# A change to a kernel

A Trainium2 kernel in raw Bass. Each change is traced through the code before it is run; then its result is given, and at the end why.

## The inputs

From the reference program:

~~~python
D_MODEL = 1024
BATCH = 1
SEQ = 512
DEPTH = 2
CTX_LEN = 256
GRID_W = 64
HEAD_DIM = 64
A_HEADS = 6
A_KV_HEADS = 2
B_HEADS = 6
B_KV_HEADS = 2
C_GROUPS = 4
C_GROUP_DIM = 64
A_Q = A_HEADS * HEAD_DIM
A_KV = A_KV_HEADS * HEAD_DIM
B_Q = B_HEADS * HEAD_DIM
B_KV = B_KV_HEADS * HEAD_DIM
C_WIDTH = C_GROUPS * C_GROUP_DIM
MIX_WIDTH = A_Q + B_Q + C_WIDTH
D_IN = A_Q + 2 * A_KV + B_Q + 2 * B_KV + C_WIDTH
WINDOW = 128
BLOCK = 128
D_FF = 2816
ROPE_THETA = 10000.0
NORM_EPS = 1e-6
N_MOD = 9
NEG_INF = -1e30
kernel_name = "hybrid_window_axial_fourier_macaron_dit"
_drawn_inputs = setup_inputs
def setup_inputs(seed: int = 0) -> dict:
    key = jax.random.key(seed)
    ks = jax.random.split(key, 24)
    f32 = jnp.float32
    nrm = lambda k, shape, s: jax.random.normal(k, shape, f32) * s
    gain = lambda k, shape: 1.0 + 0.02 * jax.random.normal(k, shape, f32)
    D, L = DEPTH, D_MODEL
    return {
        'x': nrm(ks[0], (BATCH, SEQ, D_MODEL), 1.0),
        'c': nrm(ks[1], (BATCH, D_MODEL), 1.0),
        'ctx': nrm(ks[2], (BATCH, CTX_LEN, D_MODEL), 1.0),
        'c_ctx': nrm(ks[3], (D_MODEL,), 1.0),
        'w_ada': nrm(ks[4], (D, L, N_MOD * L), 0.5 * L ** -0.5),
        'b_ada': nrm(ks[5], (D, N_MOD * L), 0.01),
        'g_ffn1': gain(ks[6], (D, L)),
        'g_mix': gain(ks[7], (D, L)),
        'g_ffn2': gain(ks[8], (D, L)),
        'w_in': nrm(ks[9], (D, L, D_IN), L ** -0.5),
        'g_qn': gain(ks[10], (D, HEAD_DIM)),
        'g_kn': gain(ks[11], (D, HEAD_DIM)),
        'sink': nrm(ks[12], (D, A_HEADS), 0.5),
        'w_four': nrm(ks[13], (D, C_GROUPS, C_GROUP_DIM, C_GROUP_DIM), C_GROUP_DIM ** -0.5),
        'w_out': nrm(ks[14], (D, MIX_WIDTH, L), MIX_WIDTH ** -0.5),
        'w1_gate': nrm(ks[15], (D, L, D_FF), L ** -0.5),
        'w1_up': nrm(ks[16], (D, L, D_FF), L ** -0.5),
        'w1_down': nrm(ks[17], (D, D_FF, L), D_FF ** -0.5),
        'w2_gate': nrm(ks[18], (D, L, D_FF), L ** -0.5),
        'w2_up': nrm(ks[19], (D, L, D_FF), L ** -0.5),
        'w2_down': nrm(ks[20], (D, D_FF, L), D_FF ** -0.5),
        'g_final': gain(ks[21], (L,)),
    }
def setup_inputs(seed=0):
    import zlib
    import numpy as np
    out = dict(_drawn_inputs(seed))
    spreads = {}
    factors = {'ctx': 2.857,
     'b_ada': 5.073,
     'g_ffn1': 8.0,
     'g_mix': 8.0,
     'g_ffn2': 8.0,
     'g_qn': 8.0,
     'g_kn': 8.0,
     'sink': 8.0,
     'g_final': 2.748}
    for name, (base, spread) in spreads.items():
        noise = np.random.default_rng([zlib.crc32(name.encode()), seed]).standard_normal(out[name].shape)
        drawn = base * np.exp(spread * noise) if base else spread * noise
        out[name] = __import__('jax').numpy.asarray(drawn.astype(out[name].dtype))
    for name, factor in factors.items():
        out[name] = (out[name] * factor).astype(out[name].dtype)
    return out
~~~

## The kernel

This version passes the check below. Parts that the changes do not touch are left out, as marked.

~~~python
from contextlib import ExitStack
import numpy as np
import concourse.bass as bass
from concourse import mybir
F32 = mybir.dt.float32
F32R = mybir.dt.float32r
BF16 = mybir.dt.bfloat16
ALU = mybir.AluOpType
ACT = mybir.ActivationFunctionType
AX = mybir.AxisListType
P = 128
D_MODEL, SEQ, CTX, DEPTH, D_FF = 1024, 512, 256, 2, 2816
GRID_W, HD, N_MOD = 64, 64, 9
NORM_EPS, NEG_INF, ROPE_THETA = 1e-6, -1e30, 10000.0
TOK = SEQ + CTX
KD = D_MODEL // P
NF = D_FF // P
BOUNDS = (0, 5, 9, 13, 17, 22)
GROUPS = len(BOUNDS) - 1
ROOM = 5
PLAIN = 2
W_IN_TILES, W_OUT_TILES = 12, 8
PIECE = 4 * P
WHOLE_TILE = ((0, 4), (4, 8))
PIECES, RAWS, AHEAD = 5, 7, 4
SCALE = float(HD) ** -0.5
ADA_COLS = 384
FIRST_UNITS = 4
UC = ADA_COLS // P
FIRST_TILES = FIRST_UNITS * UC
EARLY = 2 * KD - FIRST_TILES
HALF = KD // 2
MODC = N_MOD * KD
MOD_TILES = DEPTH * MODC
KB, QB, KA, QA, VA, VB, UF = 0, (1, 2, 3), 4, (5, 6, 7), 8, 9, (10, 11)
# ... lines 36 to 39 left out
def spans(width):
    return [(0, SEQ), (SEQ, TOK)] if width == TOK else [(0, SEQ)]
def halves(width):
    return [(0, SEQ, 0, 0), (SEQ, TOK, SEQ, 1)] if width == TOK else [(0, SEQ // 2, 0, 0), (SEQ // 2, SEQ, SEQ, 0)]
WHOLE = KD - 2
SQ_STEPS, ACC_STEPS, X_STEPS = WHOLE + 4, WHOLE + 2, 2 * KD
class Plan:
    def __init__(self):
        self.stages, self.raws, self.pieces = [], [], []
        resid = pairs = scores = mixed = 0
# ... lines 50 to 56 left out
        for layer in range(DEPTH):
            last = layer == DEPTH - 1
            for kind in ("ffn1", "mix", "ffn2"):
# ... lines 60 to 106 left out
                resid += GROUPS * KD
        self.last_raw = len(self.raws)
        self.ada, nxt = {}, FIRST_TILES + EARLY
        for n, end in ((0, MODC - KD), (2, MODC - KD + 40), (3, MOD_TILES)):
            for unit in self.stages[n]["units"]:
                if nxt < end and unit[0] >= (3 if len(unit) == 1 else 0) and unit[0] < (NF - 1 if len(unit) == 1 else GROUPS - 1):
                    self.ada[(n, *unit)] = nxt
# ... lines 114 to 119 stand in the diff
def score_tiles(layer):
    blocks = 6 if layer < DEPTH - 1 else 4
    return [(b, kv, q, g) for b in range(2) for kv in range(2) for q in range(blocks) for g in range(3)]
def turned_from(i, nb):
    return (i % 2) * (3 * SEQ - nb * P)
# ... lines 125 to 128 left out
def build(nc, x_t, ctx_t, c_cols, c_rows, w_first, w_turned, b_ada, gains, g_final, qk_gain, sink, w_in, w_four, w_out,
          w_gu, w_down, rope, dft_chan, dft_lat, dft_ctx, out):
    plan = Plan()
    stages = plan.stages
    ctx = ExitStack()
    with ctx:
        sem_of = {}
        def sem(name):
            sem_of[name] = ctx.enter_context(nc.semaphore(name))
            return sem_of[name]
        at = [nc.sbuf_base + 31 & ~31]
        def sb(name, shape, dt=F32, offset=None):
            size = int(np.prod(shape[1:])) * (2 if dt == BF16 else 4)
            if offset is None:
                offset = at[0]
                at[0] += size + 31 & ~31
            return nc.alloc_sbuf_tensor_at(name, shape, dt, offset=offset)
# ... lines 146 to 157 left out
        modv = sb("modv", [P, 2, DEPTH * MODC])
# ... lines 159 to 178 left out
        work = at[0]
# ... lines 180 to 184 left out
        act_hi = sb("act_hi", [P, ROOM, TOK], F32R, work + 36864)
        act_lo = sb("act_lo", [P, ROOM, TOK], F32R, work + 52224)
        t1_ctx = sb("t1_ctx", [P, KD, CTX], F32, work + 59392)
        t1_lat = sb("t1_lat", [P, KD, SEQ], F32, work + 67584)
        ada_tile = sb("ada_tile", [P, 2, D_MODEL], F32, work + 67584)
        cond_row = sb("cond_row", [P, 2, D_MODEL], F32, work + 75776)
# ... lines 191 to 196 left out
        assert room >= 92160, room
# ... lines 198 to 203 stand in the diff
        qkh = sb("qkh", [P, 2, TOK], F32R, work + 12288)
# ... lines 205 to 223 left out
        corr = acc[:].rearrange("p (s n) -> p s n", s=2)
# ... lines 225 to 234 stand in the diff
        acc_first = [sem("acc_first_x"), sem("acc_first_ctx")]
        w_loaded = [sem(f"w_loaded{i}") for i in range(RAWS)]
        whi_ready, wlo_ready, piece_used = sem("whi_ready"), sem("wlo_ready"), sem("piece_used")
        s_done, traw_done, thi_done, tlo_done = sem("s_done"), sem("traw_done"), sem("thi_done"), sem("tlo_done")
        copy_done, comb_done, step_ready = sem("copy_done"), sem("comb_done"), sem("step_ready")
        consts_ready = sem("consts_ready")
        cond_ready, qkg_ready = sem("cond_ready"), sem("qkg_ready")
        ada_first_loaded = [sem(f"ada_first_loaded{i}") for i in range(4)]
# ... lines 243 to 249 stand in the diff
        silu_done, prod_done, ahi_done, alo_done = sem("silu_done"), sem("prod_done"), sem("ahi_done"), sem("alo_done")
        resid_done, sq_done, acc_done, ssq_ready = sem("resid_done"), sem("sq_done"), sem("acc_done"), sem("ssq_ready")
# ... lines 252 to 255 left out
        t1_ready, mod_done, x_ready = sem("t1_ready"), sem("mod_done"), sem("x_ready")
# ... lines 257 to 289 left out
        def down_ring(g, d):
            return (1 - pair_ring(BOUNDS[g + 1] - 1) + d) % 2
# ... lines 292 to 295 left out
        def t_parts(s):
            parts = [(t1_lat[:], 0, 0, SEQ)]
            return parts + [(t1_ctx[:], 1, SEQ, TOK)] if s["width"] == TOK else parts
# ... lines 299 to 307 left out
        def t_before(n):
            return sum(len(t_parts(s)) for s in stages[:n] if s["kind"] != "mix")
# ... lines 310 to 315 left out
        def _(sp):
            sp.dma_start(cond[:], c_cols).then_inc(const_loaded, 16)
            sp.dma_start(bias_ada[:], b_ada).then_inc(const_loaded, 16)
            def source(kind, *at):
# ... lines 320 to 322 left out
                if kind == "down":
                    w, d, a, b = at
                    return w_down[w, d][:, a * P:b * P]
                layer, j, half = at
# ... lines 327 to 339 stand in the diff
            def load_first(u):
                sp.dma_start(ada_first[u][:], w_first[u]).then_inc(ada_first_loaded[u], 16)
            load_first(0)
            sp.dma_start(cond_row[:], c_rows).then_inc(rows_loaded, 16)
            load_ada(FIRST_TILES)
            load_ada(FIRST_TILES + 1)
            load_first(1)
            load_early(FIRST_TILES + 2)
# ... lines 348 to 355 left out
            for s in stages:
                layer, n = s["layer"], s["n"]
                if s["kind"] == "mix":
# ... lines 359 to 371 left out
                    def load_stack(z):
# ... lines 373 to 380 left out
                        rows = slice(kv * HD, kv * HD + HD)
                        for half in range(2):
                            part = slice(half * HD, half * HD + HD)
# ... lines 384 to 404 left out
                for unit in s["units"]:
                    if len(unit) == 2:
                        load_w(s["down_raw"][unit], len(plan.parts(unit[0])))
                    elif n > 0 or unit[0] > 0:
                        load_w(s["raw_of"][unit[0]], 4)
                    if unit == (3,) and n in plan.first_ada:
# ... lines 411 to 416 stand in the diff
                for d in range(KD):
# ... lines 418 to 424 stand in the diff
                a11, a21, a22, a12 = range(s["raw_of"][i], s["raw_of"][i] + 4)
                k, q = s["mixed"] + i - PLAIN, s["pair"][i]
                loaded(a21)
                loaded(a22)
                if k > 0:
                    pool.wait_ge(wlo_ready, previous_sums(k) + 2)
                pool.tensor_tensor(s_one[:], raw[:, a21 % RAWS], raw[:, a22 % RAWS], ALU.add).then_inc(s_done, 1)
                loaded(a11)
                pool.wait_ge(s_done, 4 * k + 1)
                if k > 0:
                    pool.wait_ge(wlo_ready, previous_sums(k) + 3)
                pool.tensor_tensor(s_two[:], s_one[:], raw[:, a11 % RAWS], ALU.subtract).then_inc(s_done, 1)
                pool.tensor_tensor(raw[:, a21 % RAWS], raw[:, a11 % RAWS], raw[:, a21 % RAWS], ALU.subtract).then_inc(s_done, 1)
                return k, q, a11, a12
            def last_sum(k, q, a11, a12):
                loaded(a12)
                pool.wait_ge(s_done, 4 * k + 3)
# ... lines 442 to 475 stand in the diff
                    last_sum(*pending)
                if g == GROUPS - 1 and d < KD - 1:
                    sum_squares(n + 1, s["out_width"], [d])
        @block.gpsimd
        def _(pool):
# ... lines 481 to 494 left out
            pool.affine_select(out=band_mask[:, 0], in_=band_mask[:, 0], compare_op=ALU.is_ge, fill=NEG_INF,
                               base=0, pattern=[[1, P]], channel_multiplier=-1)
            pool.affine_select(out=band_mask[:, 1], in_=band_mask[:, 1], compare_op=ALU.is_ge, fill=NEG_INF,
                               base=0, pattern=[[-1, P]], channel_multiplier=1).then_inc(consts_ready, 1)
            def sum_squares(n, width, ds=range(KD - 1)):
                for d in ds:
                    for p, (a, b) in enumerate([(0, width)] if d < WHOLE else [(a, b) for a, b, _, _ in halves(width)]):
# ... lines 502 to 504 left out
                            pool.tensor_copy(acc[:, a:b], sq[:, 0, a:b]).then_inc(acc_done, 1)
# ... lines 506 to 516 stand in the diff
                pool.wait_ge(sq_first[1], d + 1)
                pool.wait_ge(acc_first[1], d - 1)
                pool.tensor_tensor(acc[:, SEQ:TOK], acc[:, SEQ:TOK], sq_ctx[:, d], ALU.add).then_inc(acc_first[1], 1)
            for s in stages:
                layer, n, ow = s["layer"], s["n"], s["out_width"]
                if s["kind"] == "mix":
                    pool.wait_ge(x_ready, X_STEPS * (n + 1))
# ... lines 524 to 548 left out
                    for i, (b, kv, q, g) in enumerate(s["tiles"]):
# ... lines 550 to 554 left out
                        pool.tensor_scalar(prob[:, i % P_RING, lo:TOK], prob[:, i % P_RING, lo:TOK], row_inv[:, i % 8:i % 8 + 1], None,
                                           ALU.mult).then_inc(scaled_pool, 1)
# ... lines 557 to 559 left out
                    for k in range(len(s["tiles"]) // 3 - 3, len(s["tiles"]) // 3):
                        split_out(k, len(s["tiles"]))
# ... lines 562 to 568 stand in the diff
            act.preload_act_table(ACT.Sqrt)
            def round_qk(q):
# ... lines 571 to 574 left out
                act.activation(qkh[:, q % 2, 0:width], roped[:, q % 2, 0:width], ACT.Copy).then_inc(qhi_done, 1)
# ... lines 576 to 616 left out
        def act_fourier(act, layer, between):
            for blk in (0, 2, 4):
                act.wait_ge(f1_done, 6 * layer + blk + 1)
                act.activation(v1[:, blk].rearrange("p c n -> p (c n)"), bank[0][:, 0:4 * P], ACT.Copy).then_inc(v1_even, 1)
            for c in range(2):
# ... lines 622 to 626 left out
                act.activation(fodd[:, c, 0:wo], odd[:, 0:wo], ACT.Copy).then_inc(fodd_done, 1)
                if c == 0:
                    round_fourier(act, layer, 0)
        def round_fourier(act, layer, c):
# ... lines 631 to 637 stand in the diff
            shift = MODC * layer + (6 if s["kind"] == "ffn2" else 0) * KD
            def ahead(q):
                if q + AHEAD < end:
                    split_hi(q + AHEAD)
            def plain_silu(i):
                act.wait_ge(piece_used, s["pair"][i] + 2)
                act.wait_ge(alo_done, p0 + i)
                act.activation(c1[:, 0:width], ring[0][:, 0:width], ACT.Silu).then_inc(silu_done, 1)
            def round_product(i):
                act.wait_ge(prod_done, p0 + i + 1)
                act.activation(act_hi[:, at_of(i), 0:width], c1[:, 0:width], ACT.Copy).then_inc(ahi_done, 1)
# ... lines 649 to 655 stand in the diff
                        act.wait_ge(piece_used, s["pair"][PLAIN])
                        dst = xh[:, 0:HALF, a:b].rearrange("p k (b e q) -> p k b e q", e=2, q=P)[:, :, :, 1]
                    else:
                        dst = th[:, x, :, a // 2:b // 2].rearrange("p k (b q) -> p k b q", q=P)
                    if x in (0, 3):
                        act.activation(dst, src, ACT.Copy).then_inc(thi_done, 1)
# ... lines 662 to 685 left out
            for unit in s["units"][PLAIN:]:
                if len(unit) == 2:
# ... lines 688 to 700 stand in the diff
                i = unit[0]
                k, q = s["mixed"] + i - PLAIN, s["pair"][i]
                a_bank, b_bank, c_bank = pair_banks(i, w2)
                ahead(q)
                if open_pair is not None:
                    round_product(open_pair)
                open_pair = i
                if i == PLAIN:
                    round_turned(3)
                act.wait_ge(piece_used, q + 1)
                if k > 0:
                    act.wait_ge(comb_done, 3 * k)
                act.activation(m1[:, 0:w2], a_bank, ACT.Copy).then_inc(copy_done, 1)
                ahead(q + 1)
                act.wait_ge(piece_used, q + 2)
                act.activation(m5[:, 0:w2], c_bank, ACT.Copy).then_inc(copy_done, 1)
# ... lines 717 to 732 stand in the diff
                for q in range(first, first + count):
                    r, cols, sums = plan.pieces[q]
                    if sums is None:
                        act.wait_ge(w_loaded[r % RAWS], 16 * (r // RAWS + 1))
                    else:
                        act.wait_ge(s_done, sums)
                    if q >= PIECES:
# ... lines 740 to 757 stand in the diff
                act.activation(sq[:, d % 2, a:b], h[:, d, a:b], ACT.Square).then_inc(sq_done, 1)
            def std(n, width, p):
                a, b, o, _ = halves(width)[p]
                act.wait_ge(ssq_ready, 2 * n + p + 1)
                act.activation(rms[:, a // P:b // P], side[:, o:o + (b - a) // P], ACT.Sqrt, bias=eps[:],
                               scale=1.0 / D_MODEL).then_inc(std_done, 1)
# ... lines 764 to 771 left out
            def norm(n, width, layer, stage, resid=None):
# ... lines 773 to 791 left out
                for p, (a, b, _, c) in enumerate(halves(width)):
                    for d in range(KD):
                        if p == 0 and d == 3:
                            late_square(KD - 1)
                            split_hi(stages[n]["first"] + 2, 2)
# ... lines 797 to 799 left out
                        act.wait_ge(t1_ready, X_STEPS * n + KD * p + d + 1)
                        col = MODC * layer + 3 * KD * stage + d
                        t1 = t1_lat[:, d, a:b] if b <= SEQ else t1_ctx[:, d]
# ... lines 803 to 815 stand in the diff
                if u >= 2:
# ... lines 817 to 827 stand in the diff
                if d >= 2:
                    act.wait_ge(acc_first[0], d - 1)
                act.activation(sq_lat[:, d % 2], h[:, d, 0:SEQ], ACT.Square).then_inc(sq_first[0], 1)
                if d == HALF + 1:
                    read_row(3)
            split_hi(0, 2)
# ... lines 834 to 839 left out
            def square_after(s, before, n, d, ow):
# ... lines 841 to 846 left out
            for s in stages:
                layer, n, width, ow = s["layer"], s["n"], s["width"], s["out_width"]
                if s["kind"] == "mix":
                    act_w_in(act, s, split_hi)
                    tiles = s["tiles"]
                    for i in range(len(tiles) + LAG + 6):
# ... lines 853 to 857 left out
                        if 0 <= j < len(tiles):
                            b, kv, q, g = tiles[j]
                            sj, tr = s["scores"] + j, (s["scores"] + j) // 3
                            nb = len(key_blocks(b, q)) + 2
# ... lines 862 to 876 left out
                        if i < len(tiles):
# ... lines 878 to 886 left out
                            act.activation(prob[:, i % P_RING, lo:TOK], ring[i % 2][:, lo:TOK], ACT.Exp,
                                           bias=neg_max[:, i % 4:i % 4 + 1],
                                           accum_out=row_sum[:, i % 4:i % 4 + 1]).then_inc(exp_done, 1)
                    act.preload_act_table(ACT.Sqrt)
                    for d in range(W_OUT_TILES):
                        if 0 < d < KD - 1:
                            split_hi(s["tile"][W_IN_TILES + d + 1], 2)
# ... lines 894 to 900 stand in the diff
                    norm(n + 1, nx["width"], nx["layer"], 1 if nx["kind"] == "mix" else 0, before)
                else:
                    norm(n + 1, SEQ, None, None, before)
        def dve_w_in(dve, s, split_lo):
            layer = s["layer"]
            e0, q0 = W_IN_TILES * layer, 8 * layer
# ... lines 907 to 1025 left out
        def dve_ffn(dve, s, split_lo, ada_slot, ada_slot_end, ada_bias, one_gate, residual, early_residual):
# ... lines 1027 to 1084 left out
            for unit in s["units"][PLAIN:]:
# ... lines 1086 to 1132 left out
                dve.tensor_tensor(c1_odd, in_blocks(c_bank), in_blocks(u2[:, 0:w2]), ALU.add).then_inc(comb_done, 1)
                ahead(q + 6)
                product_odd(i)
                ada_slot_end((n, *unit))
        @block.vector
        def _(dve):
            def split_lo(first, count=1):
                for q in range(first, first + count):
                    r, cols, sums = plan.pieces[q]
                    src = raw[:, r % RAWS] if r is not None else (s_one if sums % 4 == 1 else s_two)[:]
# ... lines 1143 to 1153 stand in the diff
                dve.tensor_tensor(modv[:, :, a:b], modv[:, :, a:b],
                                  bias_ada[:, a:b].rearrange("p (o n) -> p o n", o=1).broadcast_to([P, 2, b - a]), ALU.add).then_inc(ada_biased, 1)
            def ada_slot(key):
                i = plan.ada.get(key)
                if i is not None:
# ... lines 1159 to 1165 stand in the diff
                    ada_bias(i - KD, i)
            def gates(n, layer, stage):
                if n > 0:
                    dve.wait_ge(resid_done, stages[n]["resid"])
# ... lines 1170 to 1172 left out
            def one_gate(n, layer, stage, d):
                col = MODC * layer + (3 * stage + 2) * KD + d
                dve.wait_ge(ada_lat_done, col - FIRST_TILES + 1)
                dve.wait_ge(ada_ctx_done, col - FIRST_TILES + 1)
# ... lines 1177 to 1182 left out
            def norm(n, width, layer, stage, before=None):
# ... lines 1184 to 1215 left out
                for p, (a, b, o, c) in enumerate(halves(width)):
                    base = X_STEPS * n + KD * p
                    dve.wait_ge(rstd_spread[p], n + 1)
                    for d in range(KD + 1):
# ... lines 1220 to 1225 left out
                        if d < KD:
                            t1 = t1_lat[:, d, a:b] if b <= SEQ else t1_ctx[:, d]
                            dve.scalar_tensor_tensor(out=t1, in0=h[:, d, a:b], scalar=vec_scale[:, c, d:d + 1],
                                                     in1=side[:, o:o + b - a], op0=ALU.mult, op1=ALU.mult).then_inc(t1_ready, 1)
                        if d >= 1:
# ... lines 1231 to 1233 left out
                            t1 = t1_lat[:, e, a:b] if b <= SEQ else t1_ctx[:, e]
# ... lines 1235 to 1247 left out
            def late_residual(before, d):
# ... lines 1249 to 1251 left out
                dve.scalar_tensor_tensor(out=h[:, d, a:b], in0=ring[out_ring(before, d)][:, o:o + b - a], scalar=vec_gate[:, c, d:d + 1],
                                         in1=h[:, d, a:b], op0=ALU.mult, op1=ALU.add).then_inc(resid_done, 1)
# ... lines 1254 to 1260 left out
            dve.wait_ge(const_loaded, 16 * 2)
            dve.wait_ge(cond_ready, 1)
# ... lines 1263 to 1272 stand in the diff
            dve.wait_ge(more_loaded, 16 * 5)
            dve.wait_ge(first_turned, FIRST_UNITS)
            for c in range(2):
                dve.tensor_tensor(modv[:, c, 0:FIRST_UNITS * UC], ring[1][:, 0:2 * FIRST_UNITS * UC].rearrange("p (m c) -> p c m", c=2)[:, c],
# ... lines 1277 to 1279 left out
            for s in stages:
# ... lines 1281 to 1300 left out
        def pe_mixer(pe, s, product, product_pair, last_products):
# ... lines 1302 to 1304 left out
            e0 = W_IN_TILES * layer
# ... lines 1306 to 1472 left out
            for d in range(2, WHOLE):
# ... lines 1474 to 1480 stand in the diff
            of_t = lambda y, x, k: y[:, x, k, 0:w2].rearrange("p (b q) -> p b q", q=P)
            def block_product(bank, q, moving, start):
                pe.wait_ge(wlo_ready, q + 1)
                out = bank.rearrange("p (b q) -> p b q", q=P)
                for k in range(HALF):
                    w_h, w_l = (w[:, q % PIECES, k * P:(k + 1) * P] for w in (whi, wlo))
                    x_h, x_l = moving(k)
                    for m, (w, x) in enumerate(((w_h, x_h), (w_h, x_l), (w_l, x_h))):
                        last = pe.matmul(out, w, x, start=(start and k == 0 and m == 0), stop=(k == HALF - 1 and m == 2),
                                         skip_group_check=not start)
                last.then_inc(piece_used, 1)
# ... lines 1492 to 1495 left out
            def seven_products(i):
# ... lines 1497 to 1517 left out
                if g > 0 and place == 0:
                    pe.wait_ge(resid_done, s["resid"] + KD * g)
                block_product(b_bank, q + 3, x_block(HALF, 0), True)
                if i == PLAIN:
                    pe.wait_ge(tlo_done, done + 3 * turned)
                pe.wait_ge(copy_done, 3 * k + 3)
                block_product(a_bank, q + 4, t_block(2), False)
                block_product(c_bank, q + 5, x_block(HALF, 1), False)
                if i == PLAIN:
# ... lines 1527 to 1532 stand in the diff
            product(ring[0], q, WHOLE_TILE, xh, xl, width)
            pe.wait_ge(prod_done, p0 + 1)
            product(ring[1], q + 2, WHOLE_TILE, xh, xl, width)
# ... lines 1536 to 1553 stand in the diff
            def product(out, q, parts, xs_hi, xs_lo, width, k_wait=None):
                for j, (k0, k1) in enumerate(parts):
                    pe.wait_ge(wlo_ready, q + j + 1)
                    for k in range(k0, k1):
                        if k_wait:
                            k_wait(k)
                        w_h, w_l = (w[:, (q + j) % PIECES, (k - k0) * P:(k - k0 + 1) * P] for w in (whi, wlo))
                        for m, (w, x) in enumerate(((w_h, xs_hi), (w_h, xs_lo), (w_l, xs_hi))):
                            for a, b in spans(width)[::1 if (3 * k + m) % 2 == 0 else -1]:
                                last = pe.matmul(out[:, a:b], w, x[:, k, a:b], start=(k == 0 and m == 0),
                                                 stop=(k == parts[-1][1] - 1 and m == 2))
                    last.then_inc(piece_used, 1)
            def part_product(k, out, q, parts, xs_hi, xs_lo, part):
                a, b, o, _ = part
                j, k0 = [(j, p[0]) for j, p in enumerate(parts) if p[0] <= k < p[1]][0]
                w_h, w_l = (w[:, (q + j) % PIECES, (k - k0) * P:(k - k0 + 1) * P] for w in (whi, wlo))
                for m, (w, x) in enumerate(((w_h, xs_hi), (w_h, xs_lo), (w_l, xs_hi))):
                    last = pe.matmul(out[:, o:o + b - a], w, x[:, k, a:b], start=(k == 0 and m == 0), stop=(k == parts[-1][1] - 1 and m == 2))
                return last
            def last_products(s, at_q, parts, xs_hi, xs_lo, at):
                n, width, nk = s["n"] + 1, s["out_width"], parts[-1][1]
# ... lines 1575 to 1662 left out
            for s in stages:
# ... lines 1664 to 1670 stand in the diff
def columns_of_w_in():
    a_q, a_k, a_v, b_q, b_k, b_v, u = 0, 384, 512, 640, 1024, 1152, 1280
    head = lambda base, i: list(range(base + i * HD, base + (i + 1) * HD))
    run = lambda base: list(range(base, base + P))
    pairs = lambda base: [head(base, g) + head(base, g + 3) for g in range(3)]
    tiles = [run(b_k)] + pairs(b_q) + [run(a_k)] + pairs(a_q) + [run(a_v), run(b_v), run(u), run(u + P)]
    return [i for tile in tiles for i in tile]
def rows_of_w_out():
    head = lambda base, i: list(range(base + i * HD, base + (i + 1) * HD))
    rows = [i for base in (0, 384) for g in range(3) for i in head(base, g) + head(base, g + 3)]
# ... lines 1681 to 1711 left out
    down = np.stack([a[f"w{i}_down"].reshape(DEPTH, NF, P, KD, P).transpose(0, 3, 2, 1, 4) for i in (1, 2)], 1)
    rope, chan, lat, ctx = shape_constants()
# ... lines 1714 to 1738 left out
~~~

## The check

Each version is built for the chip and then run in the instruction-level simulator with its race detector on. The run must end, and the outputs must be finite and agree with the reference within bounds. A version can fail by a data race, a semaphore race, a deadlock, NaN or inf, wrong values, a read of memory that it has not written, or a refusal by the build. The simulator fills memory that was never written with NaN and refuses most reads of bytes that still belong to an earlier tile. The race detector takes semaphore waits and drains, with what follows from them, as order. Queue order serves between TensorE's matmuls and transposes, except in the row-tile case below; on another engine it does not order a compute instruction's write after an earlier compute instruction's read, whatever the distance. It also counts as data races, when nothing orders them, two engines on one PSUM bank and 32-partition quadrant, reads included; two matmuls from different row tiles of one tiling mode into one bank and quadrant; and two Pool instructions in which different Q7 cores both read or both write the same 16 partitions, the cores being counted from each operand's start partition. A wait on an engine's compute instruction covers its earlier compute instructions. Most reads of SBUF or PSUM bytes last written under another tensor's name are refused, padding included.

## Change 1, to the kernel above

~~~diff
--- before.py
+++ after.py
@@ -114,6 +114,13 @@
                     nxt += 1
             assert nxt == end
         self.first_ada = {n: min(i for key, i in self.ada.items() if key[0] == n) for n in (0, 2, 3)}
+        self.ada_before = {}
+        for (n, *unit), i in self.ada.items():
+            if (i + 2) in [v for key, v in self.ada.items() if key[0] == n]:
+                s = self.stages[n]
+                split = s["pair"][unit[0]] + 7 if len(unit) == 1 else s["down"][tuple(unit)] + len(self.parts(unit[0])) + AHEAD
+                r = min(r for r in range(RAWS, len(self.raws)) if self.raws[r - RAWS][1] > split)
+                self.ada_before.setdefault(r, []).append(i + 2)
     @staticmethod
     def parts(g):
         return [(0, 4)] if BOUNDS[g + 1] - BOUNDS[g] == 4 else [(0, 3), (3, 5)]
@@ -198,6 +205,8 @@
         ada_first = [sb(f"ada_first{i}", [P, KD, ADA_COLS], F32, work + 12288 * i) for i in range(4)]
         ada_early = sb("ada_early", [P, 2, D_MODEL], F32, work + 49152)
         sq_lat = sb("sq_lat", [P, 2, SEQ], F32, work + 57344)
+        ada_junk_first = sb("ada_junk_first", [P, 2, D_MODEL], BF16, work + 61440)
+        ada_junk = sb("ada_junk", [P, 2, D_MODEL], BF16, work + 75776)
         ada_rows = sb("ada_rows", [2, 2, ADA_COLS], F32, work + 83968)
         sq_ctx = sb("sq_ctx", [P, KD, CTX], F32, work)
         v2 = sb("v2", [P, 2, 6, 2 * P], F32R, work)
@@ -225,10 +234,10 @@
         osum = rstd[:].rearrange("p (s n) -> p s n", s=2)
         scratch = nc.dram_tensor("qk_parts", [8, 2, P, TOK], F32).ap()
         ring = [ctx.enter_context(nc.psum_tensor(f"ring{i}", [P, 1024], F32)) for i in range(2)]
-        row = ctx.enter_context(nc.psum_tensor("row", [P, 1536], F32))
+        row = ctx.enter_context(nc.psum_tensor("row", [P, 2048], F32))
         side = row[:, 0:1024]
-        ada_junk = side
-        bank = [ctx.enter_context(nc.psum_tensor("bank0", [P, 512], F32)), row[:, 1024:1536]]
+        bank = [row[:, 1536:2048], row[:, 1024:1536]]
+        cond_wide = row[:].rearrange("p (c n) -> p c n", c=2)
         const_loaded, more_loaded = sem("const_loaded"), sem("more_loaded")
         x_loaded, ctx_loaded = sem("x_loaded"), sem("ctx_loaded")
         sq_first = [sem("sq_first_x"), sem("sq_first_ctx")]
@@ -243,7 +252,7 @@
         ada_loaded = [sem("ada_loaded_even"), sem("ada_loaded_odd")]
         early_loaded = [sem("early_loaded_even"), sem("early_loaded_odd")]
         rows_loaded, rows_ready = sem("rows_loaded"), sem("rows_ready")
-        ada_lat_done, ada_prod_done, ada_ctx_done = sem("ada_lat_done"), sem("ada_prod_done"), sem("ada_ctx_done")
+        ada_lat_done, ada_ctx_done = sem("ada_lat_done"), sem("ada_ctx_done")
         ada_biased, first_ready = sem("ada_biased"), sem("first_ready")
         ada_row_mm, ada_row_read, first_turned = sem("ada_row_mm"), sem("ada_row_read"), sem("first_turned")
         gate_ready = sem("gate_ready")
@@ -327,13 +336,15 @@
                 return (w_in if kind == "in" else w_out)[layer, j][:, half * PIECE:(half + 1) * PIECE]
             def load_w(first, count=1):
                 for r in range(first, first + count):
+                    for i in plan.ada_before.get(r, ()):
+                        load_ada(i)
                     if r >= RAWS:
                         sp.wait_ge(wlo_ready, plan.raws[r - RAWS][1])
                     src = source(*plan.raws[r][0])
                     sp.dma_start(raw[:, r % RAWS, 0:src.shape[-1]], src).then_inc(w_loaded[r % RAWS], 16)
             def load_ada(i):
                 if i >= FIRST_TILES + EARLY:
-                    sp.wait_ge(ada_ctx_done, i - FIRST_TILES)
+                    sp.wait_ge(ada_ctx_done, i - FIRST_TILES - 1)
                 sp.dma_start(ada_tile[:, i % 2], w_turned[i - FIRST_TILES]).then_inc(ada_loaded[i % 2], 16)
             def load_early(i):
                 sp.dma_start(ada_early[:, i % 2], w_turned[i - FIRST_TILES]).then_inc(early_loaded[i % 2], 16)
@@ -411,6 +422,7 @@
                         sp.wait_ge(tlo_done, 4 * t_before(n + 1))
                         sp.dma_start(cond_row[:], c_rows).then_inc(rows_loaded, 16)
                         load_ada(plan.first_ada[n])
+                        load_ada(plan.first_ada[n] + 1)
             sp.wait_ge(stored[0], 32 * 4 * DEPTH)
             sp.wait_ge(stored[1], 32 * 4 * DEPTH)
             for p, (a, b, _, _) in enumerate(halves(SEQ)):
@@ -418,7 +430,7 @@
                     sp.wait_ge(out_ready, KD * p + d + 1)
                     sp.dma_start(out[:, d, a:b], h[:, d, a:b]).then_inc(out_stored, 16)
             sp.wait_ge(out_stored, 16 * 2 * KD)
-        def pool_ffn(pool, s, ada_product, sum_squares):
+        def pool_ffn(pool, s, sum_squares):
             n = s["n"]
             loaded = lambda r: pool.wait_ge(w_loaded[r % RAWS], 16 * (r // RAWS + 1))
             def sums(i):
@@ -442,34 +454,27 @@
                 pool.wait_ge(wlo_ready, q + 1)
                 pool.tensor_tensor(raw[:, a11 % RAWS], raw[:, a12 % RAWS], s_two[:], ALU.subtract).then_inc(s_done, 1)
             def turned_sums():
-                base, done = X_STEPS * n, 4 * t_before(n)
-                parts = t_parts(s)
-                for p, (t1, c, a, b) in enumerate(parts):
-                    pool.wait_ge(x_ready, base + (KD * (p + 1) if len(parts) == 2 else X_STEPS))
-                    v = t1.rearrange("p k (b e q) -> p (k b) e q", e=2, q=P)
-                    nb = (b - a) // P // 2 * HALF
-                    e0, o0, e4, o4 = v[:, 0:nb, 0], v[:, 0:nb, 1], v[:, nb:2 * nb, 0], v[:, nb:2 * nb, 1]
-                    for x, (out, in0, in1) in enumerate(((e0, o0, e0), (o0, o4, o0), (o4, o4, e0), (e4, e4, o4))):
+                parts, done = t_parts(s), 4 * t_before(n)
+                pool.wait_ge(x_ready, X_STEPS * (n + 1))
+                for x in range(4):
+                    for p, (t1, c, a, b) in enumerate(parts):
+                        v = t1.rearrange("p k (b e q) -> p (k b) e q", e=2, q=P)
+                        nb = (b - a) // P // 2 * HALF
+                        e0, o0, e4, o4 = v[:, 0:nb, 0], v[:, 0:nb, 1], v[:, nb:2 * nb, 0], v[:, nb:2 * nb, 1]
+                        out, in0, in1 = ((e0, o0, e0), (o0, o4, o0), (o4, o4, e0), (e4, e4, o4))[x]
                         if x in (2, 3):
-                            pool.wait_ge(traw_done, done + 4 * p + x)
+                            pool.wait_ge(traw_done, done + len(parts) * (x - 1) + p + 1)
                         pool.tensor_tensor(out, in0, in1, ALU.subtract).then_inc(traw_done, 1)
             pending = sums(PLAIN)
             turned_sums()
             last_sum(*pending)
             for unit in s["units"]:
-                tile = plan.ada.get((n, *unit))
                 if len(unit) == 1:
                     follows = PLAIN <= unit[0] and unit[0] + 1 not in BOUNDS
                     if follows:
-                        pending = sums(unit[0] + 1)
-                    if tile is not None:
-                        ada_product(tile, ada_tile[:, tile % 2])
-                    if follows:
-                        last_sum(*pending)
+                        last_sum(*sums(unit[0] + 1))
                     continue
                 g, d = unit
-                if tile is not None:
-                    ada_product(tile, ada_tile[:, tile % 2])
                 if g < GROUPS - 1 and d == 4:
                     pending = sums(BOUNDS[g + 1])
                 if g < GROUPS - 1 and d == 5:
@@ -506,11 +511,6 @@
                         else:
                             pool.wait_ge(acc_done, ACC_STEPS * (n - 1) + d)
                             pool.tensor_tensor(acc[:, a:b], acc[:, a:b], sq[:, d % 2, a:b], ALU.add).then_inc(acc_done, 1)
-            def ada_product(i, tile):
-                pool.wait_ge(ada_lat_done, i - FIRST_TILES + 1)
-                pool.tensor_tensor(tile, tile, cond_row[:, 1], ALU.mult).then_inc(ada_prod_done, 1)
-            for i in range(FIRST_TILES, FIRST_TILES + EARLY):
-                ada_product(i, (ada_tile if i < FIRST_TILES + 2 else ada_early)[:, i % 2])
             pool.wait_ge(sq_first[1], 2)
             pool.tensor_tensor(acc[:, SEQ:TOK], sq_ctx[:, 0], sq_ctx[:, 1], ALU.add).then_inc(acc_first[1], 1)
             for d in range(2, KD - 1):
@@ -562,7 +562,7 @@
                     pool.wait_ge(olo_done, (s["scores"] + len(s["tiles"])) // 3)
                     sum_squares(n + 1, ow)
                     continue
-                pool_ffn(pool, s, ada_product, sum_squares)
+                pool_ffn(pool, s, sum_squares)
         def act_w_in(act, s, split_hi):
             layer = s["layer"]
             e0, q0 = W_IN_TILES * layer, 8 * layer
@@ -631,7 +631,7 @@
             wd = w_in_width(layer, UF[0])
             act.wait_ge(fsum_done, 2 * layer + c + 1)
             act.activation(xh[:, 6 + c, 0:wd], fsum[:, c, 0:wd], ACT.Copy).then_inc(fhi_done, 1)
-        def act_ffn(act, s, split_hi, ada_next, ada_slot, make_rows, square_after):
+        def act_ffn(act, s, split_hi, widen_rows, square_after):
             n, layer, width, p0 = s["n"], s["layer"], s["width"], s["pairs"]
             end = stages[n + 1]["first"] if n + 1 < len(stages) else len(plan.pieces)
             w2, done = width // 2, t_before(n)
@@ -649,7 +649,7 @@
             def round_turned(x):
                 parts = t_parts(s)
                 for p, (t1, c, a, b) in enumerate(parts):
-                    act.wait_ge(traw_done, 4 * (done + p) + (1, 3, 2, 4)[x])
+                    act.wait_ge(traw_done, 4 * done + len(parts) * (0, 2, 1, 3)[x] + p + 1)
                     v = t1.rearrange("p k (b e q) -> p k b e q", e=2, q=P)
                     src = (v[:, 0:HALF, :, 0], v[:, HALF:KD, :, 1], v[:, 0:HALF, :, 1], v[:, HALF:KD, :, 0])[x]
                     if x == 3:
@@ -688,13 +688,11 @@
                     g, d = unit
                     if (g, d) == (GROUPS - 1, 0):
                         act.preload_act_table(ACT.Sqrt)
-                    ada_next((n, *unit))
                     for e in range(len(plan.parts(g))):
                         ahead(s["down"][unit] + e)
                     if open_pair is not None:
                         round_product(open_pair)
                         open_pair = None
-                    ada_slot((n, *unit))
                     if g == GROUPS - 1:
                         square_after(s, (GROUPS - 1) * KD, n, d, s["out_width"])
                     continue
@@ -717,16 +715,14 @@
                 ahead(q + 2)
                 act.wait_ge(piece_used, q + 3)
                 act.activation(u2[:, 0:w2], a_bank, ACT.Copy).then_inc(copy_done, 1)
-                ada_next((n, *unit))
                 ahead(q + 3)
-                if i == PLAIN and n in plan.first_ada:
-                    make_rows((0, 2, 3).index(n) + 2)
                 ahead(q + 4)
-                ada_slot((n, *unit))
                 ahead(q + 5)
                 act.wait_ge(comb_done, 3 * k + 3)
                 act.activation(c1[:, 0:width], c1[:, 0:width], ACT.Silu).then_inc(silu_done, 1)
                 ahead(q + 6)
+                if i == PLAIN and n in plan.first_ada:
+                    widen_rows((0, 2, 3).index(n) + 2)
         @block.scalar
         def _(act):
             def split_hi(first, count=1):
@@ -740,18 +736,6 @@
                         act.wait_ge(piece_used, q - PIECES + 1)
                     src = raw[:, r % RAWS] if r is not None else (s_one if sums % 4 == 1 else s_two)[:]
                     act.activation(whi[:, q % PIECES, 0:cols], src[:, 0:cols], ACT.Copy).then_inc(whi_ready, 1)
-            def ada_sum(i, tile):
-                act.wait_ge(ada_prod_done, i - FIRST_TILES + 1)
-                act.activation(tile, tile, ACT.Copy, accum_out=modv[:, 1, i:i + 1]).then_inc(ada_ctx_done, 1)
-            def ada_next(key):
-                i = plan.ada.get(key)
-                if i is not None and (key[0], i + 1) in [(k[0], v) for k, v in plan.ada.items()]:
-                    act.wait_ge(ada_ctx_done, i - FIRST_TILES)
-                    act.dma_start(ada_tile[:, (i + 1) % 2], w_turned[i + 1 - FIRST_TILES]).then_inc(ada_loaded[(i + 1) % 2], 16)
-            def ada_slot(key):
-                i = plan.ada.get(key)
-                if i is not None:
-                    ada_sum(i, ada_tile[:, i % 2])
             def square(n, d, a, b):
                 if d >= 2:
                     act.wait_ge(acc_done, ACC_STEPS * (n - 1) + d - 1)
@@ -803,13 +787,16 @@
                         act.activation(xh[:, d, a:b], t1, ACT.Identity, bias=modv[:, c, col:col + 1]).then_inc(mod_done, 1)
                     if p == 0 and stage != 1:
                         act.preload_act_table(ACT.Silu)
-            def make_rows(times):
+            def widen_rows(times):
                 act.wait_ge(rows_loaded, 16 * times)
-                act.activation(cond_row[:], cond_row[:], ACT.Silu).then_inc(rows_ready, 1)
+                for c in range(2):
+                    last = act.activation(cond_wide[:, c], cond_row[:, c], ACT.Silu)
+                last.then_inc(rows_ready, 1)
             act.preload_act_table(ACT.Silu)
             act.wait_ge(const_loaded, 16 * 2)
             act.activation(scond[:], cond[:], ACT.Silu).then_inc(cond_ready, 1)
-            make_rows(1)
+            act.wait_ge(rows_loaded, 16)
+            act.activation(cond_row[:], cond_row[:], ACT.Silu).then_inc(rows_ready, 1)
             act.preload_act_table(ACT.Sqrt)
             def read_row(u):
                 act.wait_ge(ada_row_mm, u + 1)
@@ -817,11 +804,7 @@
                     act.wait_ge(first_turned, u - 1)
                 act.activation(ada_rows[:, u % 2], ring[0][0:2, u % 2 * SEQ:u % 2 * SEQ + ADA_COLS], ACT.Copy).then_inc(ada_row_read, 1)
             read_row(0)
-            ada_sum(FIRST_TILES, ada_tile[:, 0])
-            ada_sum(FIRST_TILES + 1, ada_tile[:, 1])
             read_row(1)
-            ada_sum(FIRST_TILES + 2, ada_early[:, 0])
-            ada_sum(FIRST_TILES + 3, ada_early[:, 1])
             read_row(2)
             act.wait_ge(x_loaded, 16)
             for d in range(KD):
@@ -894,7 +877,7 @@
                         square_after(s, 0, n, d, ow)
                     norm(n + 1, stages[n + 1]["width"], layer, 2, s["resid"])
                     continue
-                act_ffn(act, s, split_hi, ada_next, ada_slot, make_rows, square_after)
+                act_ffn(act, s, split_hi, widen_rows, square_after)
                 before = s["resid"] + (GROUPS - 1) * KD
                 if n + 1 < len(stages):
                     nx = stages[n + 1]
@@ -1143,11 +1126,12 @@
                     dve.wait_ge(whi_ready, q + 1)
                     dve.tensor_tensor(wlo[:, q % PIECES, 0:cols], src[:, 0:cols], whi[:, q % PIECES, 0:cols].bitcast(F32),
                                       ALU.subtract).then_inc(wlo_ready, 1)
-            def ada_columns(i, tile):
-                if i > FIRST_TILES:
-                    dve.wait_ge(ada_lat_done, i - FIRST_TILES)
-                dve.scalar_tensor_tensor(out=ada_junk, in0=tile, scalar=1.0, in1=cond_row[:, 0], op0=ALU.mult,
-                                         op1=ALU.mult, accum_out=modv[:, 0, i:i + 1]).then_inc(ada_lat_done, 1)
+            def ada_columns(i, tile, rows, junk):
+                for c, done in ((0, ada_lat_done), (1, ada_ctx_done)):
+                    if i > FIRST_TILES:
+                        dve.wait_ge(done, i - FIRST_TILES)
+                    dve.scalar_tensor_tensor(out=junk[:, c], in0=tile, scalar=1.0, in1=rows[:, c], op0=ALU.mult,
+                                             op1=ALU.mult, accum_out=modv[:, c, i:i + 1]).then_inc(done, 1)
             def ada_bias(a, b):
                 dve.wait_ge(ada_lat_done, b - FIRST_TILES)
                 dve.wait_ge(ada_ctx_done, b - FIRST_TILES)
@@ -1159,7 +1143,7 @@
                     if i == plan.first_ada[key[0]]:
                         dve.wait_ge(rows_ready, (0, 2, 3).index(key[0]) + 2)
                     dve.wait_ge(ada_loaded[i % 2], 16 * ((i - FIRST_TILES) // 2))
-                    ada_columns(i, ada_tile[:, i % 2])
+                    ada_columns(i, ada_tile[:, i % 2], cond_wide, ada_junk)
             def ada_slot_end(key):
                 i = plan.ada.get(key)
                 if i is not None and i % KD == 0 and i // KD % 3 != 0 and i > FIRST_TILES + EARLY and i != MODC - KD:
@@ -1263,10 +1247,10 @@
             dve.wait_ge(rows_ready, 1)
             for i in range(FIRST_TILES, FIRST_TILES + 2):
                 dve.wait_ge(ada_loaded[i % 2], 16)
-                ada_columns(i, ada_tile[:, i % 2])
+                ada_columns(i, ada_tile[:, i % 2], cond_row, ada_junk_first)
             for i in range(FIRST_TILES + 2, FIRST_TILES + EARLY):
                 dve.wait_ge(early_loaded[i % 2], 16)
-                ada_columns(i, ada_early[:, i % 2])
+                ada_columns(i, ada_early[:, i % 2], cond_row, ada_junk_first)
             ada_bias(FIRST_TILES, FIRST_TILES + EARLY)
             for d in range(KD - 1):
                 sum_first(d)
@@ -1474,7 +1458,7 @@
                 slot_free(pe, s, out_r + d)
                 product(ring[out_ring(s, d)], out_at[d], WHOLE_TILE, xh, xl, s["out_width"])
             last_products(s, out_at, WHOLE_TILE, xh, xl, (4, 2))
-        def pe_ffn(pe, s, product, product_pair, last_products):
+        def pe_ffn(pe, s, product, part_product, product_pair, last_products):
             n, width, p0 = s["n"], s["width"], s["pairs"]
             w2, done, turned = width // 2, 4 * t_before(n), len(t_parts(s))
             of_x = lambda y, k, odd: even_odd(y[:, k, 0:width])[:, :, odd]
@@ -1527,6 +1511,27 @@
                     pe.wait_ge(tlo_done, done + 4 * turned)
                 pe.wait_ge(comb_done, 3 * k + 2)
                 block_product(a_bank, q + 6, x_block(0, 1), False)
+            def first_downs(g):
+                i, parts = BOUNDS[g + 1] - 1, plan.parts(g)
+                nk = parts[-1][1]
+                starts = [p[0] for p in parts]
+                def steps(d, ks):
+                    q = s["down"][g, d]
+                    for k in ks:
+                        if k in starts:
+                            pe.wait_ge(wlo_ready, q + starts.index(k) + 1)
+                        for part in spans(width):
+                            last = part_product(k, ring[down_ring(g, d)], q, parts, act_hi, act_lo, (*part, part[0], 0))
+                    return last
+                pe.wait_ge(prod_done, p0 + i)
+                pe.wait_ge(comb_done, 3 * (s["mixed"] + i - PLAIN) + 3)
+                pe.wait_ge(alo_done, p0 + i)
+                steps(0, range(nk - 1))
+                pe.wait_ge(prod_done, p0 + i + 1)
+                steps(1, range(nk - 1))
+                pe.wait_ge(alo_done, p0 + i + 1)
+                for d in range(2):
+                    steps(d, [nk - 1]).then_inc(piece_used, len(parts))
             product_pair(s, s["pair"][0], width)
             q = s["pair"][1]
             pe.wait_ge(silu_done, p0 + 1)
@@ -1536,18 +1541,10 @@
             for g in range(GROUPS):
                 for i in range(max(PLAIN, BOUNDS[g]), BOUNDS[g + 1]):
                     seven_products(i)
-                i, parts = BOUNDS[g + 1] - 1, plan.parts(g)
-                for d in range(KD if g < GROUPS - 1 else WHOLE):
-                    if d == 0:
-                        pe.wait_ge(prod_done, p0 + i)
-                        pe.wait_ge(comb_done, 3 * (s["mixed"] + i - PLAIN) + 3)
-                        pe.wait_ge(alo_done, p0 + i)
-                    elif d == 1:
-                        pe.wait_ge(prod_done, p0 + i + 1)
-                    else:
-                        pe.wait_ge(resid_done, s["resid"] + KD * g + d - 1)
-                    product(ring[down_ring(g, d)], s["down"][g, d], parts, act_hi, act_lo, width,
-                            k_wait=lambda k: pe.wait_ge(alo_done, p0 + i + 1) if d == 0 and k == parts[-1][1] - 1 else None)
+                first_downs(g)
+                for d in range(2, KD if g < GROUPS - 1 else WHOLE):
+                    pe.wait_ge(resid_done, s["resid"] + KD * g + d - 1)
+                    product(ring[down_ring(g, d)], s["down"][g, d], plan.parts(g), act_hi, act_lo, width)
             last_products(s, [s["down"][GROUPS - 1, d] for d in range(KD)], plan.parts(GROUPS - 1), act_hi, act_lo, (4, 1))
         @block.tensor
         def _(pe):
@@ -1664,7 +1661,7 @@
                 if s["kind"] == "mix":
                     pe_mixer(pe, s, product, product_pair, last_products)
                     continue
-                pe_ffn(pe, s, product, product_pair, last_products)
+                pe_ffn(pe, s, product, part_product, product_pair, last_products)
                 if s["n"] + 1 == len(stages):
                     sum_chunks(s["n"] + 1, s["out_width"], 1)
                     spread_rstd(s["n"] + 1, s["out_width"], 1)
~~~

### Trace

1. Hunks, in order.
 - Plan gains `ada_before`, a map from raw index to ada tiles.
 - SBUF gains `ada_junk_first` (work+61440) and `ada_junk` (work+75776), 4096 bytes each, BF16.
 - PSUM `row` grows to 2048 columns. `bank[0]` becomes its last quarter, and `cond_wide` views all of it as `[P, 2, 1024]`.
 - `ada_prod_done` goes.
 - SP: `load_w` issues ada loads, the `load_ada` wait drops by one, and two tiles are loaded at unit (3,).
 - Pool: `turned_sums` runs x outer and p inner. The ada products go.
 - ACT: the `round_turned` wait is renumbered, `ada_next` and `ada_slot` go, and `widen_rows` replaces `make_rows` later in unit PLAIN.
 - DVE: `ada_columns` runs twice per tile, for lat and ctx.
 - PE: `first_downs` replaces d = 0 and 1 of the down loop. It touches both rings, `piece_used`, `prod_done`, `comb_done` and `alo_done`.

2. Junk spaces. `sq_lat` ends at 57344+4096 = 61440, where `ada_junk_first` starts; that ends at 65536, below `ada_tile` at 67584. It lies under `t1_ctx`, which norm 0 writes later on DVE. `ada_bias(12, 16)` first waits for both done counts to reach 4, so those writes have landed. `ada_junk` covers `cond_row[:, 0]`. Does it destroy rows still needed? ACT reads `cond_row` into `cond_wide`, and DVE waits `rows_ready` before the first tile of the stage, so the read is over.

3. Operands of `ada_columns`. In0 is SBUF; in1 is PSUM `cond_wide` in later stages and SBUF `cond_row` early. That makes at most one PSUM input, which the Trainium skill's PSUM page allows for a VectorE instruction. The junk output is SBUF, so the 4-byte rule for PSUM writes does not touch it. `modv` receives the accumulator in F32.

4. Is `row` free during a feed-forward stage? `side` already served as the junk target in that window. The definition of `pair_banks` is left out, so whether it uses `bank` cannot be read. The wait on `comb_done` before down 0 would fit `c_bank` lying in a ring, but that is not proof.

5. SP ring of tiles. Tile i goes into slot i % 2, so tile i-2 must be consumed. After tile j the ctx count is j-11, and j = i-2 gives i-13, which equals `i - FIRST_TILES - 1`. Tile 16 waits for 3 and then DVE waits `ada_loaded[0]` at 32, its second load. These counts agree. The lat read is an earlier DVE instruction than the ctx one, so the ctx wait covers it.

6. Turned sums, two parts: counts are x0 = 1,2; x1 = 3,4; x2 = 5,6; x3 = 7,8. Pool for x2, p0 waits 2·1+0+1 = 3, which is x1 p0; for x3, p0 it waits 5, which is x2 p0. ACT's `(0, 2, 1, 3)[x]` maps its x = 1 (upper half, odd) to Pool step 2, counts 5 and 6, and x = 2 to step 1, counts 3 and 4. With one part the counts become 1, 2, 3, 4, and the waits are 2 and 3. The renumbering agrees in both widths.

7. `widen_rows` at the end of unit PLAIN waits `rows_loaded`. SP issues that load after unit 3's weights and `tlo_done`. ACT has already done `round_turned(3)` and `ahead(q + 6)`, so SP's needs come from work before the wait. No cycle appears there.

8. `first_downs(0)`. Group 0 spans `BOUNDS` 0 to 5, so `parts` is `[(0, 3), (3, 5)]`, nk = 5, i = 4. Let D = `s["down"][0, 0]`; `ahead(q + 6)` of pair 4 splits up to q+10, and the down pieces start at q+7 = D, so pieces through D+3 are split. Before the change, `product` issued `last.then_inc(piece_used, 1)` after each part, so piece D was released after k = 0..2, ahead of the `alo_done` wait at k = 4. Now the order is:
 - `steps(0, range(4))` with no increment, which uses pieces D and D+1;
 - `pe.wait_ge(prod_done, p0 + 5)`, then `steps(1, range(4))` with no increment, which uses D+2 and D+3;
 - `pe.wait_ge(alo_done, p0 + 5)`;
 - only then `steps(d, [4]).then_inc(piece_used, 2)`.
 Four pieces are held in a five-slot ring, so the operands themselves fit.

9. Question: who must raise `alo_done` to p0+5, and can that engine proceed with `piece_used` at D? DVE's low part of pair 4 follows the high part, `round_product(4)` on ACT, which writes `act_hi` and increments `ahi_done`. Pair 4 is `open_pair` when ACT leaves its last pair unit. In the next unit (0, 0) ACT executes
 `for e in range(len(plan.parts(g))): ahead(s["down"][unit] + e)`
 before `round_product(open_pair)`. With two parts, e = 0 calls `split_hi(D+4)`, which waits `piece_used >= D+4-5+1 = D`; the seven products of pair 4 satisfy that. Then e = 1 calls `split_hi(D+5)`, which waits `piece_used >= D+1`.

10. Following it: D+1 needs piece D released. PE releases it only after `alo_done >= p0+5`, which needs `round_product(4)`, which stands behind ACT's wait. The DVE code that raises `alo_done` is left out, but that low part subtracts a rounded value ACT has not yet written. Could another increment fill `piece_used`? PE is the only printed releaser, and it is parked in the same `first_downs`. Could ACT skip the split? `ahead` skips only when q+AHEAD reaches `end`, the next stage's first piece, and stage 0 has dozens of pieces left. So the cycle closes: ACT waits on PE, PE waits on DVE, DVE waits on ACT.

11. Groups 1 to 3 have four blocks and one part, so e = 0 only and `split_hi(D+4)` needs D; they would go through. Group 4 has five blocks and would stick in the same way. Group 0 of stage 0 comes first, on every schedule.

12. `ada_before`, briefly. For unit (3,), split is q+7, so r lies seven raws past a raw that ends beyond piece q+7, near pair 5's weights. SP stalls there on tile 16, which needs no later raw. No second cycle is visible.

13. Weighing: the bank question in step 4 rests on an unseen line, while the cycle in steps 8 to 10 rests on printed lines with exact counts and arrives in the first feed-forward stage. The forecast is that the run stops in the first group's down product, with ACT, PE and DVE waiting on each other.

Verdict before the run: it deadlocks (chance of passing: 4 in 100).

### Result

The version deadlocked.

~~~text
DeadlockException: Deadlock detected!
simulate(): machine quiescent with 33 timeline(s) still parked — deadlock:
  core 0 I-15840: parked on SemWait { wait: SyncWait { sync_type: semaphore, id: 149, ant_name: Some("alo_done"), wait_mode: sem_ge_imm, wait_value: Some(5), wait_reg: None }, receive_overhead_ns: 29 }
  core 0 I-1961: parked on SemWait { wait: SyncWait { sync_type: semaphore, id: 110, ant_name: Some("w_loaded2"), wait_mode: sem_ge_imm, wait_value: Some(96), wait_reg: None }, receive_overhead_ns: 8 }
  core 0 I-215: parked on SemWait { wait: SyncWait { sync_type: semaphore, id: 116, ant_name: Some("wlo_ready"), wait_mode: sem_ge_imm, wait_value: Some(35), wait_reg: None }, receive_overhead_ns: 0 }
  core 0 I-3925: parked on SemWait { wait: SyncWait { sync_type: semaphore, id: 117, ant_name: Some("piece_used"), wait_mode: sem_ge_imm, wait_value: Some(30), wait_reg: None }, receive_overhead_ns: 8 }
  core 0 I-3927: parked on DeviceAcqui
~~~

## Trying a fix

Steps 8 to 10 found it: `piece_used` 30 is ACT waiting for D + 1, with D = 29; `alo_done` 5 is PE's wait. `wlo_ready` 35 and `w_loaded2` 96 stall behind them; the cut last line is unreadable. The repair must release piece D after k = 2, keeping D+1 held.

~~~diff
--- before.py
+++ after.py
@@ -1523,4 +1523,6 @@
                         for part in spans(width):
                             last = part_product(k, ring[down_ring(g, d)], q, parts, act_hi, act_lo, (*part, part[0], 0))
+                        if d == 0 and k + 1 in starts:
+                            last.then_inc(piece_used, 1)
                     return last
                 pe.wait_ge(prod_done, p0 + i)
@@ -1531,6 +1533,6 @@
                 steps(1, range(nk - 1))
                 pe.wait_ge(alo_done, p0 + i + 1)
-                for d in range(2):
-                    steps(d, [nk - 1]).then_inc(piece_used, len(parts))
+                steps(0, [nk - 1]).then_inc(piece_used, 1)
+                steps(1, [nk - 1]).then_inc(piece_used, len(parts))
             product_pair(s, s["pair"][0], width)
             q = s["pair"][1]
~~~

Piece D is released before PE waits for `alo_done`, so ACT can split D+5 and round pair 4. Two-part groups count 1, 1 and 2; one-part groups count 1 and 1, so the totals stay 4 and 2. Releasing D+2 early would have falsely freed D+1, so only d = 0 increments midway. The remaining risk is a race hidden by the deadlock, most of all over the widened `row` banks, whose other users are left out. A pass is likelier than not. Chance of passing: 72 in 100.

The patched version passed the check.

The run confirms the cause and the forecast, though the patched version was not run on a chip. The patch cures the fault and adds no order: `if d == 0 and k + 1 in starts:` only moves one release earlier, and one-part groups keep their counts. It gives up no part of the change, since `steps(1, range(nk - 1))` still precedes the wait on `alo_done`. Group 4 is covered by the same helper.

## Why change 1 failed

The rule comes from the code: a ring-slot release must not stand behind a wait whose fulfilment needs that slot. In the earlier passing kernel `product` incremented `piece_used` after each part, so the first part's slot was free before the last block's `k_wait`. The code's own semaphores form the cycle, so a chip would hang too (not run).

The trace in hindsight. The forecast was right, and steps 8 to 10 decided it.

Step 12 is false in "near pair 5's weights": pairs 0 to 4 take raws 0 to 19 and group 0's eight two-part downs take 20 to 35, so pair 5 starts at 36. The insertion for unit (3,) falls on the raw seven past one of pair 4's, 23 to 26, among group 0's downs.

Step 4 and step 9's account of DVE rested on left-out lines. The patched version keeps the widened `row`, `widen_rows` and the new tile loads, so under the simulator its pass settles the doubt of step 4 and shows no cycle where steps 7 and 12 looked for one.

To carry over. When a wait is moved ahead of a ring-slot release, list what must happen first, on every engine that the awaited increment depends on. If one of them must first put a piece into that ring, compute the release count it needs, for one-part and two-part groups separately.
